# A change to a kernel

A Trainium2 kernel in raw Bass. Each change is traced through the code before it is run; then its result is given, and at the end why.

## The inputs

From the reference program:

~~~python
D_MODEL = 1024
BATCH = 1
SEQ = 512
DEPTH = 1
N_HEADS = 8
N_KV_HEADS = 2
HEAD_DIM = 64
GQA_GROUP = N_HEADS // N_KV_HEADS
ATTN_DIM = N_HEADS * HEAD_DIM
KV_DIM = N_KV_HEADS * HEAD_DIM
WINDOW = 128
ATTN_BLOCK = 128
ROT_DIM = HEAD_DIM // 4
ROPE_THETA = 500000.0
CONV_DIM = D_MODEL // 2
CONV_WIDTH = 3
SPLIT_SIZES = (ATTN_DIM, KV_DIM, KV_DIM, CONV_DIM, CONV_DIM, CONV_DIM, D_MODEL, D_MODEL)
PROJ_WIDTH = sum(SPLIT_SIZES)
SPLIT_POINTS = tuple(int(v) for v in np.cumsum(SPLIT_SIZES)[:-1])
N_GROUPS = 4
EXPERTS_PER_GROUP = 8
N_EXPERTS = N_GROUPS * EXPERTS_PER_GROUP
TOP_K = 2
D_FF_EXPERT = D_MODEL // 4
MOE_BLOCK = 128
NORM_EPS = 1e-6
MASK_VALUE = -1e30
DEPTH_2 = 2
GRID_W = 64
Q_BLOCK = 128
ROPE_THETA_2 = 10000.0
EPS = 1e-6
A_HEADS = 8
A_KV_HEADS = 2
B_HEADS = 8
B_Q_RANK = 384
B_KV_RANK = 256
B_NOPE = 64
B_ROPE = 32
B_V = 64
C_HEADS = 16
C_WIN_ROWS = 8
C_WIN_COLS = 16
D_FF = 4 * D_MODEL
A_Q = A_HEADS * HEAD_DIM
A_KV = A_KV_HEADS * HEAD_DIM
def setup_inputs(seed=0):
    out = dict(first_inputs(seed))
    for name, value in second_inputs(seed + 1).items():
        if name != "x":
            out[name + "_2"] = value
    return out
def setup_inputs(seed=0):
    import zlib
    import numpy as np
    out = dict(_drawn_inputs(seed))
    spreads = {}
    factors = {'q_norm_g': 7.567,
     'k_norm_g': 8.0,
     'attn_sink': 8.0,
     'b_router_group': 7.907,
     'b_router_expert': 5.142,
     'norm_mix_2': 4.155,
     'ev_a_q_norm_2': 8.0,
     'ev_a_k_norm_2': 8.0,
     'ev_b_q_norm_2': 8.0,
     'ev_b_kv_norm_2': 8.0,
     'od_rpb_2': 7.115}
    for name, (base, spread) in spreads.items():
        noise = np.random.default_rng([zlib.crc32(name.encode()), seed]).standard_normal(out[name].shape)
        drawn = base * np.exp(spread * noise) if base else spread * noise
        out[name] = __import__('jax').numpy.asarray(drawn.astype(out[name].dtype))
    for name, factor in factors.items():
        out[name] = (out[name] * factor).astype(out[name].dtype)
    return out
~~~

## The kernel

This version passes the check below. Parts that the changes do not touch are left out, as marked.

~~~python
from contextlib import ExitStack
import numpy as np
import concourse.bass as bass
from concourse import mybir
F = mybir.dt.float32
R = mybir.dt.float32r
I32 = mybir.dt.int32
U32 = mybir.dt.uint32
ALU = mybir.AluOpType
ACT = mybir.ActivationFunctionType
AX = mybir.AxisListType.X
T = 512
D = 1024
KB = 1024
BASE = 16512
EPS = 1e-6
# ... lines 17 to 20 left out
IN1, CONV, GATE, OUT1 = 0, 6, 18, 50
IN2, LOWC, ROT, UQ, UK, UV, EVO = 58, 64, 69, 70, 78, 82, 83
FFN0, QKV, ODO, FFN1, END = 91, 155, 179, 187, 251
KBS = [(0, 2), (0, 3), (1, 4), (2, 4)]
# ... lines 25 to 30 stand in the diff
def after(e, sem, n):
    if n > 0:
        e.wait_ge(sem, n)
class Steps:
    def __init__(self, sem):
        self.sem, self.n = sem, 0
    def add(self, instruction):
        self.n += 1
        instruction.then_inc(self.sem, 1)
class Heads:
    def __init__(self, pairs, unit0, pair0, kbs, scale, out_banks, sink=False, mask=None, sets=2):
        self.pairs, self.unit0, self.pair0, self.kbs, self.sets = pairs, unit0, pair0, kbs, sets
        self.scale, self.out_banks, self.sink, self.mask = scale, out_banks, sink, mask
        self.n = 4 * pairs
        self.end = self.n + LAG
        self.step0 = unit0 // 2
    def step(self, s):
        return s // 4, s % 4
    def scores(self, s):
        return 2 * (s % self.sets)
    def columns(self, kb):
        qs = [b for b in range(4) if self.kbs[b][0] <= kb < self.kbs[b][1]]
        return qs[0] * 128, (qs[-1] + 1) * 128
def program(nc, A):
    ctx = ExitStack()
    with ctx:
        def sem(name):
            return ctx.enter_context(nc.semaphore(name))
        def at(name, shape, dt, kb):
            return nc.alloc_sbuf_tensor_at(name, shape, dt, offset=BASE + int(kb * KB))
        banks = ctx.enter_context(nc.psum_tensor("bank", [128, 8, 512], F))
        bank = [banks[:, i, :] for i in range(8)]
        X = at("X", [128, 8, T], F, 0)
        H = [at(f"H{i}", [128, 2, 8, T], R, 16 + 32 * i) for i in range(2)]
        raw = [at(f"raw{i}", [128, 1024], F, 80 + 4 * i) for i in range(6)]
        whi = [at(f"whi{i}", [128, 1024], R, k) for i, k in enumerate((104, 112, 116))]
        wlo = [at(f"wlo{i}", [128, 1024], R, k) for i, k in enumerate((108, 120, 124))]
        ident = at("ident", [128, 128], F, 128)
        ones = at("ones", [128, 128], F, 128.5)
        bones = at("bones", [128, 128], F, 129)
        permF = at("permF", [128, 128], F, 129.5)
        permA = at("permA", [128, 128], F, 130)
        permB = at("permB", [128, 128], F, 130.5)
# ... lines 74 to 86 left out
        rbc = at("rbc", [128, T], F, 136)
        acc = at("acc", [128, T], F, 138)
        tm = [at(f"tm{i}", [128, T], F, 140 + 2 * i) for i in range(2)]
        rc, fcol, gslot = keep[:, 0:4], keep[:, 16:20], keep[:, 24:40]
# ... lines 91 to 105 left out
        PbF = [at(f"PbF{i}", [128, 384], F, k) for i, k in enumerate((138, 139.5, 141, 142.5, 156, 157.5))]
# ... lines 107 to 144 left out
        ropeA = at("ropeA", [128, 2, T], F, 156)
        ropeB = [at("ropeB0", [128, T], F, 160), at("ropeB1", [128, T], F, 204)]
        turnQ = [at(f"turnQ{i}", [128, T], F, 156 + 2 * i) for i in range(2)]
        qA = at("qA", [128, 4, T], F, 144)
        kA = at("kA", [128, T], F, 152)
        vA = at("vA", [128, 4, 128], F, 154)
        CH = at("CH", [128, 2, 5, T], R, 182)
        KR = at("KR", [128, T], F, 202)
        ZA = [[at(f"w{n}{i}", [128, T], F, k + 2 * i) for i in range(2)] for n, k in (("z", 162), ("s", 166), ("n", 170))]
        facc = [at(f"facc{i}", [128, T], F, 76 + 2 * i) for i in range(2)]
        r2 = at("r2", [128, T], F, 74)
# ... lines 156 to 164 stand in the diff
        PbB = [at(f"PbB{i}", [128, T], F, k) for i, k in enumerate((178, 180, 182, 184, 186, 204))]
        U = at("U", [128, 2, 8, T], R, 144)
        fu = [at(f"fu{i}", [128, T], F, 176 + 2 * i) for i in range(4)]
# ... lines 168 to 171 left out
        bia = [at(f"bia{i}", [128, 896], F, 192 + 3.5 * i) for i in range(2)]
        PTC = [[at("PTC0", [128, 4, T], F, 48), at("PTC1", [128, 4, T], F, 56)],
               [at("PTC2", [128, 4, T], F, 64), at("PTC3", [128, 4, T], F, 72)]]
# ... lines 175 to 181 stand in the diff
        VEC = {}
        for n, (name, w) in enumerate(VECS):
            VEC[name] = sum(k for _, k in VECS[:n])
        def col(name, i=0):
            c = VEC[name] + i
            return vec[:, c:c + 1]
        def turned(h, PT, b):
            lo, hi = h.kbs[b]
            if h is hF:
                r, c = PACKED[b]
                return PT[:, r:r + hi - lo, c:c + 128]
            return PT[:, lo:hi, b * 128:(b + 1) * 128]
        def turned_keys(h, PT, kb):
            q0, q1 = h.columns(kb)
            if h is hF:
# ... lines 197 to 202 stand in the diff
            return ap.rearrange("p (r b c) -> p r b c", b=4, c=16)
        def blocked(ap):
            return ap.rearrange("p (b r c) -> p r b c", b=4, c=16)
# ... lines 206 to 214 left out
        s_tabB, s_tabQ = sem("s_ropeB"), sem("s_turn")
        s_bia = [[sem(f"s_bia{hd}{part}") for part in range(3)] for hd in range(2)]
        s_hi, s_lo, s_tile, s_free = sem("split_hi"), sem("split_lo"), sem("tile_done"), sem("bank_freed")
        s_hhi, s_hlo, s_wr = sem("scaled_hi"), sem("scaled_lo"), sem("router_scaled")
        s_sq, s_acc, s_ssq, s_rexp, s_rbc = sem("squared"), sem("squares_added"), sem("square_sum"), sem("root_first"), sem("root")
        s_zsq, s_bones, s_hrt, s_hrt2, s_qn = sem("head_squared"), sem("head_sum"), sem("head_root"), sem("head_root2"), sem("head_normed")
        s_perm, s_cos, s_sin, s_rope = sem("turned"), sem("by_cos"), sem("by_sin"), sem("rotated")
        s_vt, s_vnat = sem("v_turned"), sem("v_natural")
        s_score, s_mx, s_ng, s_ex, s_es = sem("scores"), sem("row_max"), sem("sink_less_max"), sem("exps"), sem("sink_exp")
        s_rs, s_nm, s_tr, s_ptv, s_pta = sem("row_scale"), sem("probs"), sem("probs_turned"), sem("pt_even"), sem("pt_odd")
        s_pv, s_oh, s_ol = sem("values"), sem("out_hi"), sem("out_lo")
        s_u, s_cv1, s_cv, s_chi, s_clo = sem("conv_in"), sem("conv_mid"), sem("conv_out"), sem("conv_hi"), sem("conv_lo")
        s_ga, s_gc, s_mg, s_mhi, s_mlo = sem("gate_attn"), sem("gate_conv"), sem("merged"), sem("merged_hi"), sem("merged_lo")
# ... lines 228 to 236 left out
        s_ch, s_fsum, s_fac, s_fmean, s_froot, s_frdy, s_fc, s_fcol, s_kc, s_uv, s_vb = (
            sem("factor_hi"), sem("factor_added"), sem("factor_sum"), sem("factor_mean"), sem("factor_root"),
            sem("factor_ready"), sem("factor_col_mm"), sem("factor_col"), sem("k_copies"), sem("v_product"), sem("v_scaled"))
        s_relu, s_usq, s_uhi, s_ulo = sem("relu"), sem("relu_squared"), sem("u_hi"), sem("u_lo")
        own_act, own_vec = Steps(sem("act_step")), Steps(sem("vec_step"))
        def three(e, out, c, k, m, hi, lo, first, last, turned=False):
            wh = whi[c % 3][:, k * m:(k + 1) * m]
            wl = wlo[c % 3][:, k * m:(k + 1) * m]
# ... lines 245 to 247 left out
        def product(e, c, n, tiles):
            e.wait_ge(s_lo, c + 1)
            count = len(tiles)
            for k, (hi, lo) in enumerate(tiles):
                last = three(e, bank[n][:, :], c, k, 128, hi, lo, k == 0, k == count - 1)
            last.then_inc(s_tile, 1)
# ... lines 254 to 263 left out
        def slices(e, c, n, tiles, k0, k1):
            if k0 == 0:
                e.wait_ge(s_lo, c + 1)
            for k in range(k0, k1):
                hi, lo = tiles[k]
                last = three(e, bank[n][:, :], c, k, 128, hi, lo, k == 0, k == 7)
            if k1 == 8:
                last.then_inc(s_tile, 1)
# ... lines 272 to 274 left out
        def turn_four(e, out, src, idn, w=128):
            for b in range(4):
                last = e.transpose(out[:, b * w:(b + 1) * w], src(b), idn)
            return last
# ... lines 279 to 282 left out
        def rotate_mm(e, i, g, perm, m):
            e.wait_ge(s_qn, g + 1)
            after(e, s_sin, g - 1)
            e.matmul(bank[6 + i % 2][:, :], perm[:, :], m[:, :], start=True, stop=True).then_inc(s_perm, 1)
        def heads_tensor(e, h, q, k, v, v_ready, ready, PT, Pb):
# ... lines 288 to 303 left out
            for t in range(h.end):
# ... lines 305 to 315 left out
                if u >= 0:
                    pi, b = h.step(u)
                    lo, hi = h.kbs[b]
                    for hd in range(2):
                        out, pb = bank[TURN_BANKS[hd]], Pb[(2 * u + hd) % 6]
                        e.wait_ge(s_nm, h.unit0 + 2 * u + hd + 1)
                        if u:
                            e.wait_ge(s_pta if hd else s_ptv, h.step0 + u)
# ... lines 324 to 332 left out
        def tensor_front(e):
            n1 = n_tiles(H[0])
# ... lines 335 to 351 left out
            e.wait_ge(s_qn, 4)
            turn_four(e, bank[5], lambda b: ZF[0][1][:, b * 128:(b + 1) * 128], ident[:, :]).then_inc(s_vt, 1)
# ... lines 354 to 357 left out
            for t in heads_tensor(
                    e, hF, lambda pi, hd, b: qF[64 * hd:64 * hd + 64, pi, b * 128:(b + 1) * 128],
                    lambda pi, hd, lo, hi: kF[64 * hd:64 * hd + 64, lo * 128:hi * 128],
                    lambda pi, kb, hd: vF[:, kb, 64 * hd:64 * hd + 64], lambda pi: e.wait_ge(s_vnat, 1), ready, PTF, PbF):
                if t < hF.end:
# ... lines 363 to 365 left out
                    slices(e, c, conv_bank(c), n1, 4 * (t % 2), 4 * (t % 2) + 4)
                else:
                    e.wait_ge(s_mx, 32)
                    product(e, GATE + 1, 0, n1)
# ... lines 370 to 387 stand in the diff
            def logits(k):
# ... lines 389 to 398 stand in the diff
            logits(7).then_inc(s_lg, 1)
            e.wait_ge(s_acc, 14)
            for b in range(4):
                last = e.matmul(bank[4][:, b:b + 1], acc[:, b * 128:(b + 1) * 128], ones[:, 0:1], start=True, stop=True)
            last.then_inc(s_ssq, 1)
            e.wait_ge(s_lgs, 1)
            turn_four(e, bank[6], lambda b: lgs[:, b * 128:(b + 1) * 128], ident[0:36, 0:36], 36).then_inc(s_lt, 1)
# ... lines 406 to 422 left out
            e.matmul(bank[6][0:1, 0:1], fl[:, 0:1], ones[:, 0:1], start=True, stop=True).then_inc(s_flp, 1)
# ... lines 424 to 485 left out
        def tensor_rest(e):
# ... lines 487 to 495 left out
            for x in range(NE):
# ... lines 497 to 499 left out
                e.matmul(gate[:, :], ones[:, :], odg[:, :], start=True, stop=True).then_inc(r_gate, 1)
# ... lines 501 to 516 left out
        def tensor_back(e):
            n3 = n_tiles(H[0])
# ... lines 519 to 521 left out
            for i in range(5):
                if i:
                    e.wait_ge(s_free, 58 + i)
                product(e, 61 + i, (3 + i) % 4, n3)
                if i >= 1:
                    if i == 2:
# ... lines 528 to 606 stand in the diff
                    e.wait_ge(s_ex, 96)
                    mix = n_tiles(H[1])
                    products(e, (83, 84), (0, 1), mix, 0, 7, s_ol, 4)
            products(e, (83, 84), (0, 1), mix, 7, 8, s_ol, 4)
# ... lines 611 to 616 left out
            def value_tile(i):
                e.wait_ge(s_free, freed(QKV + 16 + i))
                after(e, s_vnat, i if i >= 2 else 0)
                turn_four(e, bank[4 + i % 2], lambda b: tm[i % 2][:, b * 128:(b + 1) * 128], ident[:, :]).then_inc(s_vt, 1)
# ... lines 621 to 630 left out
            for t in heads_tensor(
# ... lines 632 to 634 left out
                    lambda pi: e.wait_ge(s_vnat, 2 + pi + 1), ready_c, PTC, PbC):
                if t == 1:
# ... lines 637 to 639 left out
                    e.wait_ge(s_vnat, 10)
                if t == hC.end:
                    e.wait_ge(s_mx, 160)
                    odd = n_tiles(H[0])
# ... lines 644 to 680 left out
        def split_hi(e, last):
            while act_split[0] <= min(last, END - 1):
                c = act_split[0]
                kt, m = chunks[c][1:]
                e.wait_ge(s_raw[c % 6], 16 * (c // 6 + 1))
                after(e, s_tile, c - 2)
                if c == IN2:
                    e.wait_ge(s_dnm, 2 * NP - 4)
                e.copy(whi[c % 3][:, 0:kt * m], raw[c % 6][:, 0:kt * m]).then_inc(s_hi, 1)
                act_split[0] += 1
# ... lines 691 to 718 left out
        def heads_scalar(e, h, PT, Pb, hi_out, view=None):
# ... lines 720 to 755 left out
        def scalar_front(e):
# ... lines 757 to 810 left out
            e.wait_ge(s_tile, OUT1 + 8)
            for n in range(8):
                b, hf = n // 2, n % 2
                e.wait_ge(s_rowt, n + 1)
                e.activation(rows[b][:, hf * 512:(hf + 1) * 512], bank[n % 4][:, :], ACT.Copy, bias=0.0,
                             scale=rc[:, b:b + 1]).then_inc(s_rows, 1)
                if hf:
                    e.wait_ge(s_rows, n + 1)
                    e.dma_start(A["hrow"][b * 128:(b + 1) * 128, :], rows[b][:, :]).then_inc(s_hrow, 16)
# ... lines 820 to 823 left out
        def scalar_experts(e):
            e.preload_act_table_set("silu_and_others")
            for p in range(NP):
# ... lines 827 to 833 left out
                e.activation(yb[p % 2][:, 0:512], bank[5][:, :], ACT.Copy, bias=0.0,
                             scale=gslot[:, p:p + 1]).then_inc(s_ya, 1)
# ... lines 836 to 845 left out
        def scalar_back(e):
# ... lines 847 to 851 left out
            split_hi(e, 63)
            root(e, 2, 7, True)
            for i in range(5):
                e.wait_ge(s_free, 58 + i + 1)
# ... lines 856 to 900 stand in the diff
            project_scalar(e, EVO, 3, H[0], "gf0")
            ffn_scalar(e, FFN0, 3, H[1], "gm1")
            split_hi(e, QKV + 4)
            root(e, 4, 7, True)
            for i in range(2, 23):
                split_hi(e, QKV + i + 2)
            for t in heads_scalar(e, hC, PTC, PbC, lambda i: by_row(H[0][:, 0, i, :]), blocked):
# ... lines 908 to 925 left out
        def ffn_scalar(e, f0, j, Hn, gname):
            root(e, j, 7, False)
            for q in range(4):
                for i in range(8):
# ... lines 930 to 936 left out
                    e.activation(b[:, :], a[:, :], ACT.Square).then_inc(s_usq, 1)
                    e.wait_ge(s_usq, g + 1)
                    if i == 0 and q:
                        e.wait_ge(s_tile, f0 + 16 * q)
# ... lines 941 to 949 left out
        def split_lo(e, last):
            while vec_split[0] <= min(last, END - 1):
                c = vec_split[0]
                kt, m = chunks[c][1:]
                e.wait_ge(s_hi, c + 1)
                h = whi[c % 3][:, 0:kt * m]
                e.tensor_tensor(wlo[c % 3][:, 0:kt * m], raw[c % 6][:, 0:kt * m], h.bitcast(F),
                                ALU.subtract).then_inc(s_lo, 1)
                vec_split[0] += 1
# ... lines 959 to 967 left out
        def own(e, instruction):
            own_vec.add(instruction)
            e.wait_ge(own_vec.sem, own_vec.n)
        def newton(e, total, n, y2, y, out):
            own(e, e.scalar_tensor_tensor(y2[:, :], total[:, :], n * EPS, y2[:, :], ALU.add, ALU.mult))
            own(e, e.tensor_scalar(y2[:, :], y2[:, :], -0.5 / n, 1.5, ALU.mult, ALU.add))
            return e.tensor_tensor(out[:, :], y[:, :], y2[:, :], ALU.mult)
# ... lines 975 to 989 left out
        def rotate(e, i, g, sin, z, s, out):
            e.wait_ge(s_perm, g + 1)
            e.tensor_tensor(s[:, :], bank[6 + i % 2][:, :], sin, ALU.mult).then_inc(s_sin, 1)
            e.wait_ge(s_cos, g + 1)
            e.wait_ge(s_sin, g + 1)
            e.tensor_tensor(out, z[:, :], s[:, :], ALU.add).then_inc(s_rope, 1)
        def natural(e, n, g, out, w=128):
            e.wait_ge(s_vt, g + 1)
            e.tensor_copy(out, bank[n][:, 0:4 * w].rearrange("p (a b) -> p a b", b=w)).then_inc(s_vnat, 1)
        def heads_vector(e, h, PT, Pb, mask, mask_ready, lo_out, hi_in, view=None):
# ... lines 1000 to 1059 left out
        def vector_front(e):
# ... lines 1061 to 1083 left out
            def conv_take(c):
# ... lines 1085 to 1087 left out
                e.wait_ge(s_tile, c + 1)
                if j == 0:
                    after(e, s_clo, i - 1)
                    e.tensor_tensor(ta[:, :], src, rbc[:, :], ALU.mult).then_inc(s_free, 1)
                elif j == 1:
                    e.tensor_tensor(tb[:, :], src, rbc[:, :], ALU.mult).then_inc(s_free, 1)
                    e.wait_ge(s_free, c + 1)
                    e.tensor_tensor(u[:, 1:T + 1], ta[:, :], tb[:, :], ALU.mult).then_inc(s_u, 1)
                else:
# ... lines 1097 to 1100 left out
                    e.tensor_tensor(tc[:, :], src, rbc[:, :], ALU.mult).then_inc(s_free, 1)
                    e.wait_ge(s_free, c + 1)
                    e.tensor_tensor(ta[:, :], tc[:, :], tb[:, :], ALU.mult).then_inc(s_cv, 1)
            def conv_rest(i):
                e.wait_ge(s_chi, i + 1)
                e.tensor_tensor(conv_lo(i), cf[3 * (i % 2)][:, :], conv_hi(i).bitcast(F), ALU.subtract).then_inc(s_clo, 1)
# ... lines 1107 to 1112 left out
            for t in heads_vector(e, hF, PTF, PbF, lambda hd, b: maskF[:, 128 if b == 0 else 0:256 if b == 3 else 384],
# ... lines 1114 to 1123 left out
                if t % 2:
                    split_lo(e, 12 + t // 2)
                if t == hF.end:
                    conv_rest(3)
                    split_lo(e, GATE + 3)
            for i in range(8):
# ... lines 1130 to 1136 stand in the diff
                after(e, s_mlo, i - 1)
# ... lines 1138 to 1149 stand in the diff
                e.tensor_tensor(M1[:, 1, i, :], gb[:, :], M1[:, 0, i, :].bitcast(F), ALU.subtract).then_inc(s_mlo, 1)
            e.wait_ge(s_zero, 128)
            e.wait_ge(s_const, 176)
            e.tensor_tensor(wr[:, :, :], wr[:, :, :], g2.unsqueeze(2).to_broadcast([128, 8, 36]), ALU.mult).then_inc(s_wr, 1)
            for i in range(8):
                split_lo(e, min(OUT1 + max(i + 2, 4), IN2 - 1))
# ... lines 1156 to 1272 left out
        def vector_rest(e):
# ... lines 1274 to 1283 left out
            for x in range(NE):
# ... lines 1285 to 1301 left out
                for i in range(8):
                    e.wait_ge(r_down, 8 * x + i + 1)
                    after(e, r_add, 8 * x + i)
                    e.tensor_tensor(X[:, i, :], X[:, i, :], bank[5 + (8 * x + i) % 3][:, :], ALU.add).then_inc(r_add, 1)
            e.wait_ge(r_add, 8 * NE)
        def vector_back(e):
# ... lines 1308 to 1314 left out
            for i in range(5):
                head_in(e, 58 + i, i, 5 + i, ZA, i % 4)
                split_lo(e, 61 + i + 2)
                if i >= 1:
                    if i == 1:
                        e.wait_ge(s_tab, 48)
# ... lines 1321 to 1381 stand in the diff
                    split_lo(e, EVO + 1)
                if t == hB.end:
                    split_lo(e, EVO + 2)
            project_vector(e, EVO, 3, H[0], "gf0", 16)
            ffn_vector(e, FFN0, 3, H[1], "gm1", 24)
            split_lo(e, QKV + 4)
            fine_root(e, 2, 7)
            e.wait_ge(s_rbc, 5)
            e.wait_ge(s_tile, QKV)
            own(e, e.tensor_scalar(rb8[:, :], rbc[:, :], 0.125, None, ALU.mult))
            def value_in(i):
                e.wait_ge(s_tile, QKV + 16 + i + 1)
# ... lines 1394 to 1398 left out
            for i in range(23):
# ... lines 1400 to 1404 left out
                if i < 16:
                    dst = (qC if i < 8 else kC)[:, i % 8, :]
                    e.wait_ge(s_tile, c + 1)
# ... lines 1408 to 1434 left out
        def ffn_vector(e, f0, j, Hn, gname, n):
            e.wait_ge(s_rbc, j + 1)
            for q in range(4):
                for i in range(8):
# ... lines 1439 to 1442 left out
                    e.wait_ge(s_tile, c + 1)
                    after(e, s_usq, g - 1)
                    e.scalar_tensor_tensor(a[:, :], bank[i % 4][:, :], 0.0, rbc[:, :], ALU.max, ALU.mult).then_inc(s_free, 1)
# ... lines 1446 to 1455 left out
        def rotate_cos(e, i, g, cos, m, z):
            e.wait_ge(s_qn if g < 10 else s_free, g + 1 if g < 10 else ROT + 1)
            e.tensor_tensor(z[:, :], m[:, :], cos, ALU.mult).then_inc(s_cos, 1)
        def heads_pool(e, h, Pb):
            for t in range(h.n):
                lo, hi = h.kbs[h.step(t)[1]]
                nk = (hi - lo) * 128
                e.wait_ge(s_rs, h.step0 + t + 1)
                for hd in range(2):
# ... lines 1465 to 1476 stand in the diff
            e.wait_ge(s_hrow, 64)
            e.wait_ge(s_idx, 2)
            gather(e, 0)
# ... lines 1480 to 1502 left out
                add_both(e, b, 1).then_inc(s_wodd, 1)
        def gpsimd_back(e):
# ... lines 1505 to 1519 stand in the diff
        chunks += [(A["w2_uk"][i], 2, 128) for i in range(4)] + [(A["w2_uv"], 2, 512)]
        chunks += [(A["w2_evo"][i], 8, 128) for i in range(8)]
        for l in range(2):
            if l:
                chunks += [(A["w2_qkv"][i], 8, 128) for i in range(24)] + [(A["w2_odo"][i], 8, 128) for i in range(8)]
            for q in range(4):
                chunks += [(A[f"w_up{l}"][8 * q + i], 8, 128) for i in range(8)]
# ... lines 1527 to 1539 left out
        def load_gu(e, x):
            e.dma_start(GU[x % 7][:, :, :], A["w_gu"][x].rearrange("p (k n) -> p k n", n=512)).then_inc(s_gu[x % 7], 16)
        def load_dn(e, x):
            e.dma_start(DN[x % 6][:, :, :], A["w_dn"][x].rearrange("p (k n) -> p k n", n=1024)).then_inc(s_dn[x % 6], 16)
        def sync_front(e):
            e.dma_start(vec[:], A["vec"]).then_inc(s_vec, 16)
# ... lines 1546 to 1549 left out
            for tile, name in consts:
                src = A[name]
                if name == "w_router":
                    src = src.rearrange("p (k n) -> p k n", n=36)
                if name == "c_tok":
                    src = src.rearrange("p (k a) -> p k a", a=2)
                e.dma_start(tile[:], src).then_inc(s_const, 16)
            load(e, 5)
            e.dma_start(ropeF[:, :, :], A["c_ropeF"].rearrange("p (a t) -> p a t", a=2)).then_inc(s_tab, 16)
            e.dma_start(maskF[:, :], A["c_maskF"]).then_inc(s_tab, 16)
            load(e, 15)
            e.wait_ge(s_zset, 1)
            for i in range(8):
                if i % 2 == 0 and i:
                    load(e, 3 * (i // 2) + 12)
                e.dma_start(A["ybuf"][i * 128:(i + 1) * 128, :], zero[:, :]).then_inc(s_zero, 16)
# ... lines 1566 to 1737 left out
    def tiles(w, m=128):
# ... lines 1739 to 1748 left out
    a["w1_ga"] = tiles(w[:, 2304:3328])
    a["w1_gc"] = tiles(w[:, 3328:4352])
    a["w1_ap"] = tiles(arr("w_attn_proj")[0][pair])
    a["w1_cp"] = tiles(arr("w_conv_proj")[0])
# ... lines 1753 to 1787 left out
    for base, nb, first, lo in ((0, 2, 0, 0), (256, 3, 1, 0), (640, 2, 3, 2)):
# ... lines 1789 to 1820 left out
def kernel(**inputs):
# ... lines 1822 to 1825 left out
    A = {}
    for name, a in arrays.items():
        A[name] = nc.dram_tensor("in_" + name, a.shape, mybir.dt.from_np(a.dtype), kind="ExternalInput").ap()
    A["hrow"] = nc.dram_tensor("hrow", (T, D), F, kind="Internal").ap()
    A["ybuf"] = nc.dram_tensor("ybuf", (2 * T, D), F, kind="Internal").ap()
    A["outT"] = nc.dram_tensor("outT", (128, 8 * T), F, kind="ExternalOutput").ap()
# ... lines 1832 to 1835 left out
~~~

## The check

Each version is built for the chip and then run in the instruction-level simulator with its race detector on. The run must end, and the outputs must be finite and agree with the reference within bounds. A version can fail by a data race, a semaphore race, a deadlock, NaN or inf, wrong values, a read of memory that it has not written, or a refusal by the build. The simulator fills memory that was never written with NaN and refuses most reads of bytes that still belong to an earlier tile. The race detector takes semaphore waits and drains, with what follows from them, as order. Queue order serves between TensorE's matmuls and transposes, except in the row-tile case below; on another engine it does not order a compute instruction's write after an earlier compute instruction's read, whatever the distance. It also counts as data races, when nothing orders them, two engines on one PSUM bank and 32-partition quadrant, reads included; two matmuls from different row tiles of one tiling mode into one bank and quadrant; and two Pool instructions in which different Q7 cores both read or both write the same 16 partitions, the cores being counted from each operand's start partition. A wait on an engine's compute instruction covers its earlier compute instructions. Most reads of SBUF or PSUM bytes last written under another tensor's name are refused, padding included.

## Change 1, to the kernel above

~~~diff
--- before.py
+++ after.py
@@ -25,6 +25,7 @@
 PACKED = [(0, 0), (0, 128), (2, 0), (3, 128)]
 FULL = [(0, 4)] * 4
 TURN_BANKS = (4, 7)
+UV_BANKS = (4, 7, 6, 5)
 LAG = 2
 def freed(c):
     return c + 1 if c < UV else c
@@ -156,9 +157,9 @@
         fq = [at(f"fq{i}", [128, T], F, 178 + 2 * i) for i in range(2)]
         PTA = [[at("PTA0", [128, 4, T], F, 162), at("PTA1", [128, 4, T], F, 170)],
                [at("PTA2", [128, 4, T], F, 26), at("PTA3", [128, 4, T], F, 34)]]
-        PbA = [at(f"PbA{i}", [128, T], F, k) for i, k in enumerate((56, 58, 60, 62, 72, 42))]
-        qB = at("qB", [128, 8, T], F, 16)
-        kB = at("kB", [128, 8, T], F, 32)
+        PbA = [at(f"PbA{i}", [128, T], F, k) for i, k in enumerate((56, 58, 60, 62, 72, 138))]
+        qB = [at(f"qB{i}", [128, T], F, k) for i, k in enumerate((16, 18, 20, 22, 24, 42, 44, 46))]
+        kB = at("kB", [128, 8, T], F, 26)
         vB = at("vB", [128, 4, T], F, 144)
         PTB = [[at("PTB0", [128, 4, T], F, 162), at("PTB1", [128, 4, T], F, 170)],
                [at("PTB2", [128, 4, T], F, 188), at("PTB3", [128, 4, T], F, 196)]]
@@ -175,7 +176,7 @@
         PbC = [at(f"PbC{i}", [128, 384], F, k) for i, k in enumerate((199.25, 200.75, 202.25, 203.75, 205.25, 138))]
         BO = [(0, 256), (256, 640), (256, 640), (640, 896)]
         hF = Heads(4, 0, 0, KBS, 0.125, (5,), sink=True, mask=True, sets=1)
-        hA = Heads(4, 32, 4, FULL, 1.0, (5, 6))
+        hA = Heads(4, 32, 4, FULL, 1.0, (5,), sets=1)
         hB = Heads(4, 64, 8, FULL, 1.0, (5, 6))
         scale_b = float(np.float32(96.0) ** np.float32(-0.5))
         hC = Heads(8, 96, 12, KBS, 1.0, (5, 6), mask=True)
@@ -197,6 +198,10 @@
                 n = (0, 256, 640, 1024)[kb]
                 return PT[:, :, :].rearrange("p r c -> p (r c)")[:, n:n + q1 - q0]
             return PT[:, kb, q0:q1]
+        def gate_bank(c):
+            return 2 if c == GATE else (0, 1, 6, 3, 4, 5, 2, 7)[(c - 19) % 8]
+        def late_bank(c):
+            return (c - IN2) % 4 if c < LOWC + 3 else 0 if c == UK + 3 else (2, 3, 6)[(c - 67) % 3]
         def conv_bank(c):
             return c % 4 if c < CONV + 3 else (2, 3, 6)[c % 3]
         def by_row(ap):
@@ -370,18 +375,19 @@
             at_tiles = [(attn_hi(k), attn_lo(k)) for k in range(4)]
             cv_tiles = [(conv_hi(k), conv_lo(k)) for k in range(4)]
             for i in range(8):
-                for j, tiles in enumerate((n1, n1, at_tiles, cv_tiles)):
+                for j, tiles in enumerate((n1, n1, cv_tiles, at_tiles)):
                     c = GATE + 4 * i + j
                     if c < GATE + 2:
                         continue
                     if c == GATE + 2:
+                        e.wait_ge(s_clo, 4)
+                    if c == GATE + 3:
                         e.wait_ge(s_ol, 4)
-                        e.wait_ge(s_clo, 4)
                     if c == GATE + 4:
                         e.wait_ge(s_ptv, 16)
                         e.wait_ge(s_pta, 16)
-                    after(e, s_free, max(c - 7, GATE + 1) if c > GATE + 6 or c == GATE + 3 else 0)
-                    product(e, c, (c - 19) % 8, tiles)
+                    after(e, s_free, max(c - 7, GATE + 1) if c > GATE + 6 else 0)
+                    product(e, c, gate_bank(c), tiles)
             m_tiles = n_tiles(M1)
             e.wait_ge(s_free, 45)
             products(e, (50, 51), (0, 1), m_tiles, 0, 8, s_mlo, 0)
@@ -389,10 +395,9 @@
                 e.wait_ge(s_free, OUT1 + k + 1)
                 return e.matmul(bank[7][0:36, :], wr[:, k, :], X[:, k, :], start=k == 0, stop=k == 7)
             for i in range(2, 8):
-                e.wait_ge(s_free, 47 if i < 4 else 50 + i - 3)
+                e.wait_ge(s_free, 50 if i < 4 else 50 + i - 3)
                 product(e, OUT1 + i, i % 4, m_tiles)
                 if i == 2:
-                    e.wait_ge(s_free, 50)
                     e.wait_ge(s_wr, 1)
                 logits(i - 2)
             logits(6)
@@ -528,79 +533,78 @@
                         e.wait_ge(s_rbc, 3)
                     rotate_mm(e, i - 1, 5 + i - 1, permA, ZA[2][(i - 1) % 2])
                 head_sum(e, i, 5 + i, ZA[1][i % 2])
-            for c in range(66, 69):
-                e.wait_ge(s_free, c - 3)
-                product(e, c, (c - 58) % 4, n3)
-                if c == 66:
-                    rotate_mm(e, 4, 9, permA, ZA[2][0])
-                    e.wait_ge(s_free, 64)
-                    e.wait_ge(s_qn, 9)
-                    turn_four(e, bank[5], lambda b: ZA[0][1][:, b * 128:(b + 1) * 128], ident[:, :]).then_inc(s_vt, 1)
+            e.wait_ge(s_free, 63)
+            product(e, 66, late_bank(66), n3)
+            rotate_mm(e, 4, 9, permA, ZA[2][0])
+            e.wait_ge(s_free, 65)
+            product(e, 67, late_bank(67), n3)
+            e.wait_ge(s_qn, 9)
+            turn_four(e, bank[5], lambda b: ZA[0][1][:, b * 128:(b + 1) * 128], ident[:, :]).then_inc(s_vt, 1)
             cq = [(CH[:, 0, k, :], CH[:, 1, k, :]) for k in range(3)]
             ckv = [(CH[:, 0, k, :], CH[:, 1, k, :]) for k in range(3, 5)]
             def ready_a(pi, hd, b):
                 if pi == hd == b == 0:
                     e.wait_ge(s_rope, 10)
-                    e.wait_ge(s_free, 69)
+                    e.wait_ge(s_free, 67)
             for t in heads_tensor(
                     e, hA, lambda pi, hd, b: qA[64 * hd:64 * hd + 64, pi, b * 128:(b + 1) * 128],
                     lambda pi, hd, lo, hi: kA[64 * hd:64 * hd + 64, lo * 128:hi * 128],
                     lambda pi, kb, hd: vA[:, kb, 64 * hd:64 * hd + 64], lambda pi: e.wait_ge(s_vnat, 2), ready_a, PTA, PbA):
-                if t == 1:
-                    product(e, ROT, 7, n3)
-                    e.wait_ge(s_vnat, 2)
+                if t in (0, 1):
+                    if t == 0:
+                        e.wait_ge(s_free, 66)
+                    slices(e, 68, late_bank(68), n3, 4 * t, 4 * t + 4)
+                if t in (2, 3, 4):
+                    slices(e, ROT, late_bank(ROT), n3, 3 * t - 6, min(3 * t - 3, 8))
+                if t == 4:
+                    e.wait_ge(s_free, 69)
                     for a in range(2):
                         e.wait_ge(s_fsum, 2 + a)
-                        e.matmul(bank[4 + a][:, :], ones[:, :], facc[a][:, :], start=True, stop=True).then_inc(s_fac, 1)
-                if t == LAG:
-                    e.wait_ge(s_fmean, 1)
+                        e.matmul(bank[2 + a][:, :], ones[:, :], facc[a][:, :], start=True, stop=True).then_inc(s_fac, 1)
+                if t == 6:
                     e.wait_ge(s_free, 70)
-                if t == LAG + 4:
-                    e.wait_ge(s_fmean, 2)
+                    e.matmul(bank[6][:, :], permB[:, :], KR[:, :], start=True, stop=True).then_inc(s_perm, 1)
+                if 7 <= t < hA.end:
+                    c = UQ + t - 7
+                    if c == UQ:
+                        e.wait_ge(s_fmean, 2)
+                    if c == UQ + 2:
+                        e.wait_ge(s_sin, 11)
+                    e.wait_ge(s_free, c - 2)
+                    product(e, c, late_bank(c), cq if c < UK else ckv)
                 if t == hA.end:
                     e.wait_ge(s_ex, 64)
-                    for j in range(2):
-                        product(e, UQ + j, j, cq)
-                    e.wait_ge(s_ptv, 32)
-                    e.wait_ge(s_pta, 32)
-                    e.matmul(bank[7][:, :], permB[:, :], KR[:, :], start=True, stop=True).then_inc(s_perm, 1)
+                    product(e, UK + 3, late_bank(UK + 3), ckv)
                     e.wait_ge(s_frdy, 2)
                     for b in range(4):
-                        last = e.matmul(bank[2][:, b:b + 1], fq[1][0:1, b * 128:(b + 1) * 128], ones[0:1, 0:1],
+                        last = e.matmul(bank[1][:, b:b + 1], fq[1][0:1, b * 128:(b + 1) * 128], ones[0:1, 0:1],
                                         start=True, stop=True)
                     last.then_inc(s_fc, 1)
-            for i in range(2, 8):
-                if i == 2:
-                    e.wait_ge(s_fcol, 1)
-                if i >= 4:
-                    e.wait_ge(s_free, UQ + i - 3)
-                product(e, UQ + i, (2, 3, 0, 1)[(i - 2) % 4], cq)
-            for i in range(4):
-                e.wait_ge(s_free, UK + i - (3, 3, 5, 5)[i])
-                product(e, UK + i, i, ckv)
+            e.wait_ge(s_lo, UV + 1)
+            for b, n in enumerate(UV_BANKS):
+                if n == 6:
+                    e.wait_ge(s_free, UK + 1)
+                if n == 5:
+                    e.wait_ge(s_ol, 8)
+                i = 0
+                for k in range(2):
+                    hi, lo = (CH[:, a, 3 + k, b * 128:(b + 1) * 128] for a in range(2))
+                    wh, wl = (w[UV % 3][:, k * 512:(k + 1) * 512] for w in (whi, wlo))
+                    for x, w in ((hi, wh), (lo, wh), (hi, wl)):
+                        last = e.matmul(bank[n][:, :], x, w, start=i == 0, stop=i == 5)
+                        i += 1
+                last.then_inc(s_tile if b == 3 else s_uv, 1)
             def ready_b(pi, hd, b):
                 if b == 0:
                     if pi == hd == 0:
                         e.wait_ge(s_kc, 2)
+                        e.wait_ge(s_fcol, 1)
                         e.wait_ge(s_free, UK + 4)
             for t in heads_tensor(
-                    e, hB, lambda pi, hd, b: qB[:, 2 * pi + hd, b * 128:(b + 1) * 128],
+                    e, hB, lambda pi, hd, b: qB[2 * pi + hd][:, b * 128:(b + 1) * 128],
                     lambda pi, hd, lo, hi: kB[:, 2 * pi + hd, lo * 128:hi * 128],
                     lambda pi, kb, hd: vB[:, kb, 64 * (2 * pi + hd):64 * (2 * pi + hd) + 64],
                     lambda pi: e.wait_ge(s_vb, 4), ready_b, PTB, PbB):
-                if t == 1:
-                    e.wait_ge(s_lo, UV + 1)
-                    e.wait_ge(s_sin, 11)
-                    e.wait_ge(s_ol, 8)
-                    for b in range(4):
-                        n = 0
-                        for k in range(2):
-                            hi, lo = (CH[:, a, 3 + k, b * 128:(b + 1) * 128] for a in range(2))
-                            wh, wl = (w[UV % 3][:, k * 512:(k + 1) * 512] for w in (whi, wlo))
-                            for x, w in ((hi, wh), (lo, wh), (hi, wl)):
-                                last = e.matmul(bank[4 + b][:, :], x, w, start=n == 0, stop=n == 5)
-                                n += 1
-                        last.then_inc(s_tile if b == 3 else s_uv, 1)
                 if t == LAG:
                     e.wait_ge(s_vb, 4)
                 if t == hB.end:
@@ -856,45 +860,47 @@
                 head_square(e, i, 5 + i, ZA)
                 split_hi(e, min(61 + i + 2, END))
                 head_root(e, i, 5 + i, ZA, True)
-            for i in range(5):
-                c = LOWC + i
-                split_hi(e, c + 2)
-                e.wait_ge(s_tile, c + 1)
-                e.activation(CH[:, 0, i, :], bank[(c - 58) % 4][:, :], ACT.Identity, bias=0.0,
-                             scale=col("bg", i)).then_inc(s_ch, 1)
+            def factor_in(i):
+                src = bank[late_bank(LOWC + i)][:, :]
+                e.wait_ge(s_tile, LOWC + i + 1)
+                e.activation(CH[:, 0, i, :], src, ACT.Identity, bias=0.0, scale=col("bg", i)).then_inc(s_ch, 1)
                 if i == 0:
                     e.wait_ge(s_acc, 21)
                 if i == 4:
                     e.wait_ge(s_fsum, 2)
                 dst = facc[0 if i < 3 else 1] if i in (0, 3) else tm[i % 2]
-                e.activation(dst[:, :], bank[(c - 58) % 4][:, :], ACT.Square).then_inc(s_ch, 1)
+                e.activation(dst[:, :], src, ACT.Square).then_inc(s_ch, 1)
+            for i in range(3):
+                split_hi(e, LOWC + i + 2)
+                factor_in(i)
+            split_hi(e, ROT)
             for t in heads_scalar(e, hA, PTA, PbA, lambda i: H[1][:, 0, i, :]):
                 if t == 0:
-                    e.wait_ge(s_tile, 69)
-                if t == 1:
-                    split_hi(e, ROT + 2)
-                if t == 3:
+                    factor_in(3)
+                if t in (1, 2):
+                    split_hi(e, ROT + t)
+                if t == 2:
+                    factor_in(4)
+                if t >= 5:
+                    split_hi(e, min(UQ - 3 + t, UV))
+                if t == 5:
                     for a, w in ((0, 384), (1, 256)):
                         e.wait_ge(s_fmean, a + 1)
                         own_act.add(e.activation(fq[a][:, :], facc[a][:, :], ACT.Ln, bias=col("eps"), scale=1.0 / w))
                         e.wait_ge(own_act.sem, own_act.n)
                         e.activation(fq[a][:, :], fq[a][:, :], ACT.Exp, scale=-0.5).then_inc(s_froot, 1)
-                if t == hA.end:
-                    split_hi(e, UQ + 3)
             for odd in range(2):
                 p0 = 0 if odd else 64
                 e.wait_ge(s_rope, 11)
                 e.wait_ge(s_pv, 8)
                 e.copy(kB[p0:p0 + 64, :, :].rearrange("p (h o) t -> p h o t", o=2)[:, :, odd, :],
                        KR[p0:p0 + 64, :].unsqueeze(1).to_broadcast([64, 4, T])).then_inc(s_kc, 1)
-            split_hi(e, UK + 5)
+            e.wait_ge(s_fcol, 1)
+            for b, n in enumerate(UV_BANKS):
+                e.wait_ge(*((s_tile, UV + 1) if b == 3 else (s_uv, b + 1)))
+                e.activation(vB[:, b, :], bank[n][:, :], ACT.Copy, bias=0.0, scale=fcol[:, b:b + 1]).then_inc(s_vb, 1)
             for t in heads_scalar(e, hB, PTB, PbB, lambda i: H[1][:, 0, 4 + i, :]):
                 if t == 1:
-                    e.wait_ge(s_fcol, 1)
-                    for b in range(4):
-                        e.wait_ge(*((s_tile, UV + 1) if b == 3 else (s_uv, b + 1)))
-                        e.activation(vB[:, b, :], bank[4 + b][:, :], ACT.Copy, bias=0.0,
-                                     scale=fcol[:, b:b + 1]).then_inc(s_vb, 1)
                     split_hi(e, EVO + 1)
                 if t == hB.end:
                     split_hi(e, EVO + 2)
@@ -1130,7 +1136,7 @@
                 c = GATE + 4 * i
                 split_lo(e, min(c + 5, IN2 - 1))
                 ga, gb, gc, gd_ = gm[4 * (i % 2):4 * (i % 2) + 4]
-                ng = [2 if c + j == GATE else (c + j - 19) % 8 for j in range(4)]
+                ng = [gate_bank(c + j) for j in range(4)]
                 e.wait_ge(s_tile, c + 1)
                 if i == 0:
                     e.wait_ge(s_pv, 4)
@@ -1138,12 +1144,12 @@
                 e.tensor_tensor(ga[:, :], bank[ng[0]][:, :], rbc[:, :], ALU.mult).then_inc(s_free, 1)
                 e.wait_ge(s_tile, c + 2)
                 e.tensor_tensor(gc[:, :], bank[ng[1]][:, :], rbc[:, :], ALU.mult).then_inc(s_free, 1)
+                e.wait_ge(s_gc, i + 1)
+                e.wait_ge(s_tile, c + 3)
+                e.tensor_tensor(gd_[:, :], gc[:, :], bank[ng[2]][:, :], ALU.mult).then_inc(s_free, 1)
                 e.wait_ge(s_ga, i + 1)
-                e.wait_ge(s_tile, c + 3)
-                e.tensor_tensor(gb[:, :], ga[:, :], bank[ng[2]][:, :], ALU.mult).then_inc(s_free, 1)
-                e.wait_ge(s_gc, i + 1)
                 e.wait_ge(s_tile, c + 4)
-                e.tensor_tensor(gd_[:, :], gc[:, :], bank[ng[3]][:, :], ALU.mult).then_inc(s_free, 1)
+                e.tensor_tensor(gb[:, :], ga[:, :], bank[ng[3]][:, :], ALU.mult).then_inc(s_free, 1)
                 e.wait_ge(s_free, c + 4)
                 e.tensor_tensor(gb[:, :], gb[:, :], gd_[:, :], ALU.add).then_inc(s_mg, 1)
                 e.wait_ge(s_mhi, i + 1)
@@ -1321,61 +1327,88 @@
                     rotate(e, i - 1, 5 + i - 1, ropeA[:, 1, :], ZA[0][(i - 1) % 2], ZA[1][(i - 1) % 2], qA[:, i - 1, :])
                 head_scale(e, i, 5 + i, ZA, "aqg" if i < 4 else "akg", True)
             head_in(e, 63, 5, 10, ZA, 1)
-            for i in range(5):
+            def factor_take(i):
                 c = LOWC + i
-                split_lo(e, c + 2)
-                if i == 2:
-                    rotate(e, 4, 9, ropeA[:, 1, :], ZA[0][0], ZA[1][0], kA[:, :])
-                    natural(e, 5, 1, vA[:, :, :])
                 e.wait_ge(s_ch, 2 * i + 2)
-                e.scalar_tensor_tensor(CH[:, 1, i, :], bank[(c - 58) % 4][:, :], col("bg", i), CH[:, 0, i, :].bitcast(F),
+                e.scalar_tensor_tensor(CH[:, 1, i, :], bank[late_bank(c)][:, :], col("bg", i), CH[:, 0, i, :].bitcast(F),
                                        ALU.mult, ALU.subtract).then_inc(s_free, 1)
                 if i not in (0, 3):
                     a = 0 if i < 3 else 1
                     after(e, s_fsum, 1 if i == 2 else 0)
                     e.tensor_tensor(facc[a][:, :], facc[a][:, :], tm[i % 2][:, :], ALU.add).then_inc(s_fsum, 1)
+            def factor_root(a, step):
+                w = (384, 256)[a]
+                if step == 0:
+                    e.wait_ge(s_froot, a + 1)
+                    own(e, e.tensor_tensor(r2[:, :], fq[a][:, :], fq[a][:, :], ALU.mult))
+                elif step == 1:
+                    own(e, e.scalar_tensor_tensor(r2[:, :], facc[a][:, :], w * EPS, r2[:, :], ALU.add, ALU.mult))
+                elif step == 2:
+                    own(e, e.tensor_scalar(r2[:, :], r2[:, :], -0.5 / w, 1.5, ALU.mult, ALU.add))
+                elif step == 3:
+                    own(e, e.tensor_tensor(fq[a][:, :], fq[a][:, :], r2[:, :], ALU.mult))
+                else:
+                    e.tensor_tensor(fq[a][:, :], fq[a][:, :], rbc[:, :], ALU.mult).then_inc(s_frdy, 1)
+            for i in range(3):
+                split_lo(e, LOWC + i + 2)
+                if i == 2:
+                    rotate(e, 4, 9, ropeA[:, 1, :], ZA[0][0], ZA[1][0], kA[:, :])
+                factor_take(i)
             for t in heads_vector(e, hA, PTA, PbA, None, None, lambda i: H[1][:, 1, i, :], lambda i: H[1][:, 0, i, :]):
+                if t == 0:
+                    split_lo(e, ROT)
                 if t == 1:
-                    split_lo(e, ROT + 2)
+                    natural(e, 5, 1, vA[:, :, :])
+                    factor_take(3)
+                if t in (2, 3):
+                    split_lo(e, ROT + t - 1)
+                if t == 3:
+                    factor_take(4)
+                if t == 4:
+                    own(e, e.tensor_tensor(r2[:, :], rbc[:, :], rbc[:, :], ALU.mult))
+                if t == 5:
                     e.wait_ge(s_tile, ROT + 1)
-                    e.tensor_tensor(KR[:, :], bank[7][:, :], rbc[:, :], ALU.mult).then_inc(s_free, 1)
-                    own(e, e.tensor_tensor(r2[:, :], rbc[:, :], rbc[:, :], ALU.mult))
+                    e.tensor_tensor(KR[:, :], bank[late_bank(ROT)][:, :], rbc[:, :], ALU.mult).then_inc(s_free, 1)
                     for a in range(2):
                         e.wait_ge(s_fac, a + 1)
-                        e.tensor_tensor(facc[a][:, :], bank[4 + a][:, :], r2[:, :], ALU.mult).then_inc(s_fmean, 1)
-                if t in (5, 7):
-                    a, w = ((0, 384), (1, 256))[t == 7]
-                    e.wait_ge(s_froot, a + 1)
+                        e.tensor_tensor(facc[a][:, :], bank[2 + a][:, :], r2[:, :], ALU.mult).then_inc(s_fmean, 1)
+                if t >= 6:
+                    split_lo(e, min(UQ - 4 + t, UV))
+                if t == 6:
                     e.wait_ge(s_fmean, 2)
-                    own(e, e.tensor_tensor(r2[:, :], fq[a][:, :], fq[a][:, :], ALU.mult))
-                    own(e, newton(e, facc[a], w, r2, fq[a], fq[a]))
-                    e.tensor_tensor(fq[a][:, :], fq[a][:, :], rbc[:, :], ALU.mult).then_inc(s_frdy, 1)
-                if t in (9, 10):
-                    i = t - 9
-                    e.wait_ge(s_frdy, 2)
+                    factor_root(0, 0)
+                    factor_root(0, 1)
+                if t == 7:
+                    rotate(e, 0, 10, ropeB[1][:, :], tm[0], tm[1], KR[:, :])
+                if t == 8:
+                    factor_root(0, 2)
+                    factor_root(0, 3)
+                    factor_root(0, 4)
+                if t == 9:
+                    e.wait_ge(s_frdy, 1)
                     e.wait_ge(s_tabQ, 32)
-                    own_vec.add(e.scalar_tensor_tensor(turnQ[i][:, :], turnQ[i][:, :], scale_b, fq[0][:, :], ALU.mult,
-                                                       ALU.mult))
+                    for i in range(2):
+                        own_vec.add(e.scalar_tensor_tensor(turnQ[i][:, :], turnQ[i][:, :], scale_b, fq[0][:, :], ALU.mult,
+                                                           ALU.mult))
+                    e.wait_ge(own_vec.sem, own_vec.n)
+                if 9 <= t < 17:
+                    c = UQ + t - 9
+                    e.wait_ge(s_tile, c + 1)
+                    e.tensor_tensor(qB[t - 9][:, :], bank[late_bank(c)][:, :], turnQ[(t - 9) % 2][:, :],
+                                    ALU.mult).then_inc(s_free, 1)
+                if 10 <= t < 15:
+                    factor_root(1, t - 10)
                 if t == hA.end:
-                    split_lo(e, UQ + 3)
-                    e.wait_ge(s_tabB, 32)
-                    rotate(e, 1, 10, ropeB[1][:, :], tm[0], tm[1], KR[:, :])
                     e.wait_ge(s_fc, 1)
-                    e.tensor_copy(fcol, bank[2][:, 0:4]).then_inc(s_fcol, 1)
+                    e.tensor_copy(fcol, bank[1][:, 0:4]).then_inc(s_fcol, 1)
             e.wait_ge(s_pv, 8)
-            e.wait_ge(own_vec.sem, own_vec.n)
-            for i in range(8):
-                split_lo(e, UQ + max(i + 2, 3))
-                e.wait_ge(s_tile, UQ + i + 1)
-                e.tensor_tensor(qB[:, i, :], bank[i if i < 2 else (2, 3, 0, 1)[(i - 2) % 4]][:, :], turnQ[i % 2][:, :],
-                                ALU.mult).then_inc(s_free, 1)
+            e.wait_ge(s_frdy, 2)
             for i in range(4):
-                split_lo(e, UK + i + 2)
                 e.wait_ge(s_tile, UK + i + 1)
                 for odd in range(2):
                     p0 = 64 * odd
-                    last = e.tensor_tensor(kB[p0:p0 + 64, 2 * i + odd, :], bank[i][p0:p0 + 64, :], fq[1][p0:p0 + 64, :],
-                                           ALU.mult)
+                    last = e.tensor_tensor(kB[p0:p0 + 64, 2 * i + odd, :], bank[late_bank(UK + i)][p0:p0 + 64, :],
+                                           fq[1][p0:p0 + 64, :], ALU.mult)
                 last.then_inc(s_free, 1)
             for t in heads_vector(e, hB, PTB, PbB, None, None, lambda i: H[1][:, 1, 4 + i, :], lambda i: H[1][:, 0, 4 + i, :]):
                 if t == 1:
@@ -1465,12 +1498,14 @@
                     pb = Pb[(2 * t + hd) % 6]
                     e.tensor_scalar(pb[:, 0:nk], pb[:, 0:nk], st[t % 4][:, 4 + hd:5 + hd], 1.0, ALU.mult,
                                     ALU.mult).then_inc(s_nm, 1)
+                yield t
         def gpsimd_front(e):
             e.memset(zero[:, :], 0.0).then_inc(s_zset, 1)
             e.wait_ge(s_tab, 32)
             for i in range(5):
                 rotate_cos(e, i, i, ropeF[:, 0, :], ZF[2][i % 2], ZF[0][i % 2])
-            heads_pool(e, hF, PbF)
+            for t in heads_pool(e, hF, PbF):
+                pass
             e.wait_ge(s_acc, 14)
             e.memset(hb[0][:, :], 0.0).then_inc(s_zset, 1)
             e.wait_ge(s_zset, 2)
@@ -1505,15 +1540,17 @@
             e.wait_ge(s_tab, 48)
             for i in range(5):
                 rotate_cos(e, i, 5 + i, ropeA[:, 0, :], ZA[2][i % 2], ZA[0][i % 2])
-            heads_pool(e, hA, PbA)
-            e.wait_ge(s_tabB, 32)
-            rotate_cos(e, 1, 10, ropeB[0][:, :], KR, tm[0])
-            heads_pool(e, hB, PbB)
-            heads_pool(e, hC, PbC)
+            for t in heads_pool(e, hA, PbA):
+                if t == 5:
+                    e.wait_ge(s_tabB, 32)
+                    rotate_cos(e, 1, 10, ropeB[0][:, :], KR, tm[0])
+            for h, Pb in ((hB, PbB), (hC, PbC)):
+                for t in heads_pool(e, h, Pb):
+                    pass
         chunks = [(A["w1_in"][i], 8, 128) for i in range(6)]
         chunks += [(A["w1_conv"][i], 8, 128) for i in range(12)]
         for i in range(8):
-            chunks += [(A["w1_ga"][i], 8, 128), (A["w1_gc"][i], 8, 128), (A["w1_ap"][i], 4, 128), (A["w1_cp"][i], 4, 128)]
+            chunks += [(A["w1_ga"][i], 8, 128), (A["w1_gc"][i], 8, 128), (A["w1_cp"][i], 4, 128), (A["w1_ap"][i], 4, 128)]
         chunks += [(A["w1_out"][i], 8, 128) for i in range(8)]
         chunks += [(A["w2_in"][i], 8, 128) for i in range(6)] + [(A["w2_c"][i], 8, 128) for i in range(5)]
         chunks += [(A["w2_kr"][0], 8, 128)] + [(A["w2_uq"][i], 3, 128) for i in range(8)]
~~~

### Trace

1. Hunks in order.
 - `UV_BANKS` is new.
 - `PbA[5]` moves 42→138, `qB` becomes eight tiles (16..24, 42..46), `kB` moves to 26.
 - `hA` gets out bank 5 only and `sets=1`.
 - `gate_bank` and `late_bank` are new.
 - Gate products: conv before attention; `GATE+3` drops its `s_free` wait; OUT1 waits become 50.
 - Tensor: the last factor product, the other six UQ products and the UK products move into the hA loop; ROT and the first two UQ products move within it; UV precedes hB; the `s_ptv`/`s_pta` 32 waits go.
 - Scalar: `factor_in`, splits in the loop, `vB` before hB.
 - Vector: gate order, `factor_take`, `factor_root`, `qB` writes inside hA.
 - `heads_pool` yields; the KR cosine moves to t=5.
 - Chunks `w1_cp` and `w1_ap` swap.

2. Gate data: does each weight meet its tiles? Chunk j=2 is `w1_cp` with `cv_tiles`, multiplied by `gc` into `gd_`; j=3 is `w1_ap` with `at_tiles`, by `ga` into `gb`. Both have 4 slices. The sum waits `s_free` c+4. Values agree.

3. Gate banks. c=18..27 take 2,0,1,6,3,4,5,2,7,0. c=21 takes bank 6 without an `s_free` wait; conv chunk 17 used it, and `s_clo` 4 at `GATE+2` follows every conv take. c=24 takes bank 5 after `s_ol` 4; c=25 takes bank 2 after `s_free` 19, which frees c=18. c=27 waits 20, freeing c=19. At the end c=43, 44 hold banks 0, 1 (`s_free` 45 covers them), c=46 bank 3, c=49 bank 2. OUT1+2 reuses bank 2 after `s_free` 50. Closed.

4. Late banks: c=64..69 give 2,3,0,2,3,6; 70..80 cycle 2,3,6; 81 gives 0.
 - 67 waits 65 (c=64 taken); 68 waits 66 (c=65).
 - ROT in bank 6 follows `rotate_mm` g=9; `ready_a` waits `s_rope` 10.
 - The two factor sums enter banks 2 and 3 after `s_free` 69, and leave by `s_fmean` 2 before c=70.
 - KR's turn uses bank 6 after `s_free` 70; c=72 waits `s_sin` 11.
 - c=73 waits 71, c=80 waits 78: each is the chunk three earlier, taken.
 hA scores with `sets=1` keep to banks 0 and 1. Chunk 81 and the column matmul into bank 1 wait `s_ex` 64.

5. Do H[0]'s bytes (16..48) get overwritten while ROT reads them at t=2..4? `PbA[5]` left 42 for `acc`'s bytes at 138; `acc`'s square-sum readers precede `s_rbc` 3. PTA2/PTA3 occupy 26..42. The lines indexing `PT` are left out; the nested pair fits pair parity, so pair 1 starts turning at t=6, after ROT. Were the outer index the head, t=2 would collide; no printed line settles this. `qB` is written after `s_tile` 71, past ROT. `kB` is written after `s_pv` 8 by both writers, past the last PTA read.

6. Split pipeline. Scalar yield t splits chunk 67+t, needing `s_tile` ≥ 65+t, thus product 64+t, issued at tensor yield t+1. Is that a cycle? Tensor yield t+1 needs `s_free` 62+t, given at vector yield t (chunk 61+t). Vector yield t needs `s_hi` for chunk 66+t, from scalar yield t-1, and product 61+t, from tensor yield t-2. The remaining need is the exp of step t ahead of scalar yield t; its lines are left out. First trip t=6: scalar chunk 73, tensor yield 7 product 70, vector yield 6 free 70 already given. Middle t=10: chunk 77, product 74, free 72 from vector yield 10 (chunk 71, tensor yield 8). Last t=15: chunk 82, product 79, `s_free` 77 from vector yield 15. No cycle in the printed lines.

7. Early steps. Tensor yield 0..1 finishes c=68. Scalar yield 2 runs `factor_in(4)`, with `s_fsum` 2 already met by i=1, 2. Vector yield 3 gives `s_free` 69 and `s_fsum` 3. Tensor yield 4 finishes ROT and the sums. Vector yield 5 writes KR and `s_fmean` 2. Scalar yield 5 takes Ln. Pool t=5 waits `s_free` 70 and `s_tabB` 32; the table DMA is left out. Tensor yield 6 turns KR, vector yield 7 waits `s_perm` 11 and `s_cos` 11. Counts match. `tm[0]`'s last reader is the add before `s_free` 70, so Pool's write is ordered.

8. Same-engine hazards on VectorE. The Trainium skill's vector page says its DRAIN does not make a read-after-write safe. `r2` squared at t=4 ends in `own`. `factor_root(0, 0)` rewrites `r2` after `s_fmean` 2, past both readers. Steps 0 to 3 each use `own`. Step 4's `fq` is followed by `s_frdy` 1 before `turnQ`, and `own_vec` is waited before `qB`. `fq[1]` waits `s_frdy` 2 before `kB`. The rotate overwrites KR after `s_perm` and `s_cos`, both readers. Closed.

9. UV banks 4, 7, 6, 5 before hB, without the explicit `s_ptv`/`s_pta` waits. The last value product needs all turned tiles, whose copies read banks 4 and 7; it follows the `hA.end` yield and precedes UV. Its own wait is on left-out lines, but the data demands it. Bank 6 last held c=78, and `s_free` UK+1 = 79 frees it. Bank 5 waits `s_ol` 8. The vector engine frees UK after `s_pv` 8, which tensor has issued before UV: no cycle. Scalar reads in the same order; `s_uv` 1..3, then `s_tile` 83.

10. hB start. Bank 0 waits `s_free` 82, bank 1 `s_fcol`; turns in 4 and 7 come after `s_vb` 4 at t=LAG, and values in 5 and 6 after `s_vb` 4. `vB` overlays `qA` at 144, last read by scores before `s_uv`. PTB2/3 (188..204) overlay the high halves of factor tiles 3 and 4, the low halves of all five, and KR. UV precedes the hB turns, and the `s_kc` copies have read KR. PbB at 178..186 waits on scores behind `s_free` 82, after `fq[1]`'s last read.

11. V turn in bank 5: written before hA, copied by `natural` at vector t=1; the first hA value product waits `s_vnat` 2. The pool generator is drained in every use: hF, hA, hB, hC.

12. Weighing: every printed bank, byte and count closes. The riskiest new access is ROT's read of H[0] at t=2..4 beside PTA2/PTA3, closed if pair 1 is the first to use those tiles, its first turn following ROT on the tensor queue. The lag of scalar splits behind tensor is next. A pass is forecast, with left-out loop bodies as the doubt.

Verdict before the run: it passes the check (chance of passing: 77 in 100).

### Result

The version failed with a data race.

~~~text
RaceCondition: Single-core race (core 0)
READ(ropeB1_215) without proper synchronization with prior op WRITE(ropeB1_215) that updates s_ropeB to 32, but this READ only waited on s_ropeB >= 0. The prior op is SDMA packets on HWDGE queue of SP (qSPDynamicHW) engines 0,1,2,3,4,5,6,7,8,9,10,11,12,13,14,15 (#180 on engine 0).
Prior Instruction I-8963 :  SP DMACopy out=[dt.float32@ropeB1_215_set:[[512, 128], [1, 512]]] in=[dt.float32@in_c_ropeB_set+512:[[1024, 128], [1, 512]]] queue=qSPDynamicHW mode=Copy oob_is_err=True cce_op=AluOpType.bypass single_packet=False ant_dge_precooked=True  update:S[s_ropeB]+=16
Current Instruction I-17456 : DVE TensorTensor wait:S[turned]>=11 out=[dt.float32@tm1_89_set:[[512, 128], [1, 512]]] in=[dt.float32@bank_set+3072:[[4096, 128], [1, 512]], dt.float32@ropeB1_215_set:[[512, 128], [1, 512]]] op=AluOpType.mult  update:S[by_sin]++1
~~~

## Trying a fix

The message pairs the SP DMA that writes `ropeB1` and brings `s_ropeB` (`s_tabB`) to 32 with a VectorE multiply, whose printed wait is `turned` (`s_perm`) 11; its queue had waited `s_ropeB` only to 0. That multiply is the first operation of `rotate(e, 0, 10, ropeB[1][:, :], ...)`. TensorE raises `s_perm` to 11 after `s_free` 70, with no dependence on the table. Pool does wait `s_tabB` 32, but VectorE waits its `s_cos` 11 only after the multiply. Change 1 moved the rotate from `hA.end` to t=7 and dropped the `e.wait_ge(s_tabB, 32)` beside it. VectorE can take that wait itself before the multiply, directly before the rotate. `turnQ` keeps its `s_tabQ` 32, and Pool keeps its wait, so neither repeats the slip.

~~~diff
--- before.py
+++ after.py
@@ -1380,4 +1380,5 @@
                     factor_root(0, 1)
                 if t == 7:
+                    e.wait_ge(s_tabB, 32)
                     rotate(e, 0, 10, ropeB[1][:, :], tm[0], tm[1], KR[:, :])
                 if t == 8:
~~~

At 32 both table DMAs have landed in full, so the multiply is ordered after the write of `ropeB1`. No new deadlock can come of it: the same rotate already needs `s_cos` 11, which Pool gives only after its own `s_tabB` 32. No count or bank changes. The risk left is a second fault behind this one, in the later hA steps, the early UV products or the overlays at hB's start; their printed orders close, but loop bodies are left out. Chance of passing: 80 in 100.

The patched version passed the check.

The passing run confirms the cause and the one added line; the patched version was not run on a chip. The patch cures the fault: VectorE itself now waits for the table before it reads it. Every move of change 1 stays. Given up is only a sine multiply that starts before both table copies have landed. Moving `rotate`'s `s_cos` wait ahead of that multiply, so that Pool's wait reaches it, would be another place (not run). The try's ground for "No new deadlock can come of it" is incomplete: the multiply raises `s_sin` to 11, which tensor product 72 waits on, and before the patch that needed no table. Whether the table copies wait on anything after that product stands on left-out lines; the passing run shows no deadlock.

## Why change 1 failed

A wait orders only what its engine does after it, so what Pool has waited for reaches VectorE with the semaphore that VectorE waits on, and no earlier. Before the change, VectorE's own table wait at `hA.end` protected the multiply. The Trainium skill's DMA page says that data has landed only when the full increment has arrived, so nothing guarantees the table on a chip either; stale sine factors are possible (not run).

The trace in hindsight. Step 7 went wrong: "vector yield 7 waits `s_perm` 11 and `s_cos` 11. Counts match." Both waits and their counts are there, but it took the two as one gate in front of the rotation, though the printed body of `rotate` reads `sin` between them. It checked counts and the `tm[0]` overlap, but never asked which wait orders `ropeB[1]`.

Step 1 listed the tensor side's dropped `s_ptv`/`s_pta` waits, yet passed over the removed vector line. Comparing that line with the order of waits and reads in `rotate` would have shown the fault. Step 8 is right about KR being overwritten after both readers, but its "Closed" did not cover the table that `rotate` reads.

The recounted bank numbers of steps 3 and 4 and the trip numbers of step 6 hold. Step 12's "every printed bank, byte and count closes" missed an operand that a DMA writes.

To carry over. When a block moves and a wait beside it does not, check each access that the wait ordered, such as the first read of an operand that a DMA writes. What another engine has waited for counts only after this engine's own wait on that engine's later increment, or on another that follows from it.
